# A change to a kernel

A Trainium2 kernel in Tile. Each change is traced through the code before it is run; then its result is given, and at the end why.

## The inputs

From the reference program:

~~~python
D_MODEL = 1024
BATCH = 1
SEQ = 1024
DEPTH = 1
DEC_BATCH = 1
DEC_SEQ = 256
PAST_LEN = 128
D_PLE = 256
D_CONV = D_MODEL // 2
D_RWKV = D_MODEL // 2
HEAD_SIZE = 64
N_HEADS = D_RWKV // HEAD_SIZE
LORA_W = 64
LORA_A = 64
LORA_G = 128
D_FF = 11 * D_MODEL // 4
NORM_EPS = 1e-6
GN_EPS = HEAD_SIZE * 1e-5
IN_SIZES = (D_CONV, D_CONV, D_CONV, D_RWKV, D_RWKV, D_RWKV,
            LORA_W + LORA_A, LORA_W + LORA_A, LORA_G, D_MODEL, D_MODEL)
IN_COLS = sum(IN_SIZES)
kernel_name = 'hybrid_bidir_conv_rwkv7_encoder'
_drawn_inputs = setup_inputs
def setup_inputs(seed: int = 0) -> dict:
    key = jax.random.key(seed)
    ks = iter(jax.random.split(key, 48))
    L = DEPTH
    def nrm(shape, scale):
        return scale * jax.random.normal(next(ks), shape, jnp.float32)
    def gain(shape):
        return 1.0 + nrm(shape, 0.05)
    return {
        'x_prompt': nrm((BATCH, SEQ, D_MODEL), 1.0),
        'x_sample': nrm((DEC_BATCH, DEC_SEQ, D_MODEL), 1.0),
        'p_prompt': nrm((DEPTH, BATCH, SEQ, D_PLE), 1.0),
        'p_sample': nrm((DEPTH, DEC_BATCH, DEC_SEQ, D_PLE), 1.0),
        'norm_mix_pre': gain((L, D_MODEL)),
        'norm_mix_post': gain((L, D_MODEL)),
        'norm_ffn_pre': gain((L, D_MODEL)),
        'norm_ffn_post': gain((L, D_MODEL)),
        'norm_ple_post': gain((L, D_MODEL)),
        'w_in': nrm((L, D_MODEL, IN_COLS), D_MODEL ** -0.5),
        'conv_w': nrm((L, 3, D_CONV), 3 ** -0.5),
        'conv_b': nrm((L, D_CONV), 0.02),
        'w_branch_a': nrm((L, D_CONV, D_MODEL), D_CONV ** -0.5),
        'shift_mu': jax.random.uniform(next(ks), (L, 2, LORA_W + LORA_A), jnp.float32, 0.2, 0.8),
        'decay_w0': -3.0 + nrm((L, 2, D_RWKV), 1.5),
        'decay_w2': nrm((L, 2, LORA_W, D_RWKV), 0.1),
        'iclr_a0': nrm((L, 2, D_RWKV), 0.5),
        'iclr_a2': nrm((L, 2, LORA_A, D_RWKV), LORA_A ** -0.5),
        'gate_g2': nrm((L, LORA_G, D_RWKV), LORA_G ** -0.5),
        'k_k': 0.85 + nrm((L, D_RWKV), 0.05),
        'k_a': 1.0 + nrm((L, D_RWKV), 0.05),
        'r_k': nrm((L, N_HEADS, HEAD_SIZE), 0.1),
        'gn_w': gain((L, D_RWKV)),
        'gn_b': nrm((L, D_RWKV), 0.02),
        'w_branch_b': nrm((L, D_RWKV, D_MODEL), D_RWKV ** -0.5),
        'w_out': nrm((L, D_MODEL, D_MODEL), D_MODEL ** -0.5),
        'w_up': nrm((L, D_MODEL, 2 * D_FF), D_MODEL ** -0.5),
        'ffn_conv_w': nrm((L, 3, 2 * D_FF), 3 ** -0.5),
        'ffn_conv_b': nrm((L, 2 * D_FF), 0.02),
        'w_down': nrm((L, D_FF, D_MODEL), D_FF ** -0.5),
        'w_ple': nrm((L, D_PLE, D_MODEL), D_PLE ** -0.5),
        'w_ple_gate': nrm((L, D_MODEL, D_MODEL), D_MODEL ** -0.5),
    }
def setup_inputs(seed=0):
    import zlib
    import numpy as np
    out = dict(_drawn_inputs(seed))
    spreads = {}
    factors = {'conv_b': 4.466,
     'decay_w2': 3.699,
     'k_k': 3.633,
     'k_a': 3.395,
     'gn_w': 3.322,
     'gn_b': 8.0,
     'ffn_conv_b': 3.845}
    for name, (base, spread) in spreads.items():
        noise = np.random.default_rng([zlib.crc32(name.encode()), seed]).standard_normal(out[name].shape)
        drawn = base * np.exp(spread * noise) if base else spread * noise
        out[name] = __import__('jax').numpy.asarray(drawn.astype(out[name].dtype))
    for name, factor in factors.items():
        out[name] = (out[name] * factor).astype(out[name].dtype)
    return out
~~~

## The kernel

This version passes the check below. Parts that the changes do not touch are left out, as marked.

~~~python
import numpy as np
import concourse.bass as bass
import concourse.tile as tile
from concourse import mybir
F32 = mybir.dt.float32
F32R = mybir.dt.float32r
AF = mybir.ActivationFunctionType
ALU = mybir.AluOpType
PSUM = bass.MemoryType.PSUM
DRAM = bass.MemoryType.DRAM
D = 1024
T = 1280
NT = 10
NCH = 20
DC = 512
# ... lines 16 to 20 left out
OFF = dict(hc=0, b=512, c=1024, r=1536, k=2048, v=2560, zf=3072, zb=3200, gd=3328,
           gc=3456, gr=4480)
C_ID = 0
C_MQ = (128, 192)
C_MS = (256, 320)
C_IND = 384
C_EARLY = C_IND + 32
C_SCAN = C_EARLY
C_BO = C_SCAN + 1300
C_WI = C_BO + 128
C_N = C_WI + 256
def constants():
# ... lines 33 to 37 left out
    c[:, C_MQ[0]:C_MQ[0] + 64] = s <= t
    c[:, C_MS[0]:C_MS[0] + 64] = s < t
    c[:, C_MQ[1]:C_MQ[1] + 64] = s >= t
    c[:, C_MS[1]:C_MS[1] + 64] = s > t
    c[:, C_SCAN:C_SCAN + 1300] = (np.arange(1300) % 65 != 0)[None, :]
    wi = np.zeros((128, 8, 32))
    for r in range(4):
# ... lines 45 to 51 stand in the diff
class B:
    def __init__(self, tc, I, O):
        self.tc, self.nc, self.I, self.O = tc, tc.nc, I, O
    def sb(self, pool, shape, dt=F32, tag=None, bufs=None):
        kw = {} if bufs is None else dict(bufs=bufs)
        return pool.tile(shape, dt, name=tag, tag=tag, **kw)
    def split(self, x, hi, lo, lo_eng=None, hi_eng=None):
        nc = self.nc
        (hi_eng or nc.scalar).copy(hi, x)
        (lo_eng or nc.vector).tensor_tensor(lo, x, hi.bitcast(F32), ALU.subtract)
    def weight(self, pool, src, tag, bufs, lo_eng=None, raws=2, dma=None):
        nc = self.nc
        K, M = src.shape
        kt = K // 128
        raw = self.sb(pool, [128, kt, M], F32, "raw", raws)
        lo = self.sb(pool, [128, kt, M], F32R, tag + "l", bufs)
        hi = self.sb(pool, [128, kt, M], F32R, tag + "h", bufs)
        (dma or nc.sync).dma_start(raw, src.rearrange("(k p) m -> p k m", p=128))
        self.split(raw, hi, lo, lo_eng)
        return hi, lo
    def mm3(self, out, nk, st, mv, start=True, stop=True):
        nc = self.nc
        for k in range(nk):
            sh, sl = st(k)
# ... lines 76 to 84 left out
    def newton(self, pool, ms, s, n, tag, V, R=None):
# ... lines 86 to 101 left out
def build(tc, I, O, dbg=None, upto=99):
    b = B(tc, I, O)
    nc = tc.nc
    sb = b.sb
    V, A, G, PE, SP = nc.vector, nc.scalar, nc.gpsimd, nc.tensor, nc.sync
    def tok(name, i, n=1):
        if i < 8:
# ... lines 109 to 122 stand in the diff
    open_pools = {}
    def pool(name, bufs=1, space=None, side=None, waits=None):
        kw = {}
        if waits is not None:
            kw["reuse_waits"] = waits
        if space is not None:
            kw["space"] = space
        if side is not None:
            kw["side"] = side
        cm = tc.tile_pool(name=name, bufs=bufs, **kw)
        p = cm.__enter__()
        open_pools[id(p)] = cm
        return p
    def close(*ps):
        for p in ps:
# ... lines 138 to 145 stand in the diff
    d_yc = dram([DC, T], "d_yc")
    d_th = [dram([D, T], "d_thc"), dram([D, T], "d_thr")]
    d_x1 = dram([T, D], "d_x1")
    d_u2 = dram([D, 512], "d_u2")
    d_t1 = dram([512, T // 2], "d_t1")
    d_c = dram([2 * (N0 + 2), 128, 512], "d_c")
    d_act = dram([FF, T], "d_act")
    cp = pool("cp")
    cst = sb(cp, [128, C_EARLY], F32, "cst")
    ident = cst[:, C_ID:C_ID + 128]
    ind = cst[:, C_IND:C_IND + 32]
    bon = sb(cp, [128, NT, 8], F32, "bon")
    up = pool("up", side="left")
    U = sb(up, [128, 8, 2, T], F32R, "U")
    class Pin:
        def __init__(self, e):
            self.e = e
        def __getattr__(self, nm):
            f = getattr(self.e, nm)
            return lambda *a, **k: tc.keep_in_program_order(f(*a, **k))
    free = PE, V, A, G, SP
    PE, V, A, G, SP = (Pin(e) for e in free)
    pmm = pool("pmm", 2, PSUM)
    pt = pool("pt", 3, PSUM)
    psm = pool("psm", 1, PSUM)
    wp = pool("wp", 1, side="right")
    wq = pool("wq", 1, side="right")
    pend = sb(wq, [128, 2, 4, NCH], F32, "pend")
    p1 = pool("p1", 1, side="right")
    PADS = (1, 513, 1027)
    SEQP = ((1, 1024), (1027, 256))
    ucm = lambda t0, n: (lambda k: (U[:, k, 0, t0:t0 + n], U[:, k, 1, t0:t0 + n]))
    def w_in(off, m=128):
        return I["w_in"][0, :, off:off + m]
    def mm3(out, st_, mv, k, last):
        (sh, sl), (mh, ml) = st_, mv
        PE.matmul(out, sh, mh, start=k == 0, stop=False)
        PE.matmul(out, sh, ml, start=False, stop=False)
        PE.matmul(out, sl, mh, start=False, stop=k == last)
    sides = []
    soon = []
    def side(fs):
        sides.extend(fs)
    def run_side(n=1000, qs=(soon, sides)):
        for q in qs:
            while q and n > 0:
                q.pop(0)()
                n -= 1
    class Block:
        parts, us, ahead, every = 1, 13.0, 4, 4
# ... lines 196 to 201 left out
        def split(self, _):
            self.w = sb(wp, [128, 8, 128], F32R, "wh", 2), sb(wp, [128, 8, 128], F32R, "wl", 2)
            A.copy(self.w[0], self.raw)
            yield
            self.low.tensor_tensor(self.w[1], self.raw, self.w[0].bitcast(F32), ALU.subtract)
        def units(self):
# ... lines 208 to 210 left out
            for (t0, n), po in zip(TTS, PADS):
                ps = sb(pmm, [128, 512], F32, "mm")[:, 0:n]
                for k in range(8):
                    mm3(ps, (hi[:, k, :], lo[:, k, :]), ucm(t0, n)(k), k, 7)
                    yield n / 512 * 0.65
                self.evac(ps, t0, n, po)
            if self.done:
                self.done()
    class Pair:
        parts, us, ahead, every = 2, 26.0, 36, 2
# ... lines 221 to 226 left out
        def units(self):
            for x in self.blocks:
                x.begin()
            for p, q in ((0, 0), (1, 0), (0, 1), (0, 2), (1, 1), (1, 2)):
                x, (t0, n), po = self.blocks[p], TTS[q], PADS[q]
                ps = sb(pmm, [128, 512], F32, "mm")[:, 0:n]
                for k in range(8):
                    mm3(ps, (x.w[0][:, k, :], x.w[1][:, k, :]), ucm(t0, n)(k), k, 7)
                    yield n / 512 * 0.65
                x.evac(ps, t0, n, po)
                if q == 2:
                    x.done()
    class VBlock:
        parts, us, ahead, every = 4, 52.0, 112, 8
        def __init__(self):
            self.raw, self.w = [], []
        def load(self, p):
            par, kb = p // 2, p % 2
            src = I["w_in"][0, :, OFF["v"]:OFF["v"] + DC].rearrange("(k p) (h q v) -> q k p h v", p=128, q=2, v=64)[par]
            raw = sb(wp, [128, 4, 256], F32, "raw", 2)
            for k in range(4):
                SP.dma_start(raw[:, k, :].rearrange("p (h v) -> p h v", v=64), src[kb * 4 + k])
            self.raw.append(raw)
        def split(self, p):
# ... lines 251 to 256 left out
            A.copy(hi, self.raw[p])
            yield
            V.tensor_tensor(lo, self.raw[p], hi.bitcast(F32), ALU.subtract)
            self.w.append((hi, lo))
        def units(self):
            for par, i2 in [(0, 0), (1, 0)] + [(par, i2) for par in range(2) for i2 in range(1, 5)]:
                ps = sb(pmm, [128, 2, 256], F32, "mm")
                for j in range(2):
                    tk = slice((2 * i2 + j) * 128, (2 * i2 + j + 1) * 128)
                    for k in range(8):
                        hi, lo = self.w[2 * par + k // 4]
                        mm3(ps[:, j, :], (U[:, k, 0, tk], U[:, k, 1, tk]), (hi[:, k % 4, :], lo[:, k % 4, :]), k, 7)
                        if (par, i2, j) == (0, 0, 0) and k in (1, 3):
                            fill.prepare()
# ... lines 271 to 277 stand in the diff
            self.left = left
            self.q = [(x, p) for x in items for p in range(x.parts)]
            self.nl = self.ns = self.planned = 0
            self.early = {}
            self.since = 0.0
        def load_next(self):
            if self.nl < len(self.q):
# ... lines 285 to 316 left out
        def run(self, us):
            self.debt += us
            while self.debt > 0:
                self.step()
        def step(self):
            t = self.unit()
            if t is not None:
                self.debt -= t
                self.since += t
                if self.since > self.pace:
                    run_side(1)
# ... lines 328 to 332 left out
    zs, ks, kks, kns, rs_, S1 = {}, {}, {}, {}, {}, {}
    def z_block(d):
        def begin():
            S1["z", d] = sb(p1, [128, 1284], F32, "t5", 3)
            for c in (0, 1025, 1026, 1283):
                G.memset(S1["z", d][:, c:c + 1], 0.0)
        def ev(ps, t0, n, po):
            A.copy(S1["z", d][:, po:po + n], ps)
        def done():
            z = S1["z", d]
            zw, za = sb(p1, [128, T], F32R, f"zw{d}"), sb(p1, [128, T], F32R, f"za{d}")
            z32 = sb(p1, [128, T], F32, "o5", 4)
# ... lines 345 to 349 left out
            lo, hi = slice(0, 64), slice(64, 128)
            fs += [lambda: A.activation(z32[lo], z32[lo], AF.Tanh),
                   lambda: A.copy(zw[lo], z32[lo]),
                   lambda: V.tensor_tensor(zw[hi], z32[lo], zw[lo].bitcast(F32), ALU.subtract),
                   lambda: A.copy(za[hi], z32[hi]),
                   lambda: V.tensor_tensor(za[lo], z32[hi], za[hi].bitcast(F32), ALU.subtract)]
            side(fs)
            zs[d] = zw, za
        x = Block(OFF["zf" if d == 0 else "zb"], ev, begin, done)
        x.low = G
        return x
    def gd_block():
        def begin():
            S1["g32"] = sb(p1, [128, T], F32, "t5", 3)
        def ev(ps, t0, n, po):
            A.activation(S1["g32"][:, t0:t0 + n], ps, AF.Tanh, scale=0.5)
        def done():
            g = S1["g32"]
            gh, gl = sb(p1b, [128, T], F32R, "k", 2), sb(p1b, [128, T], F32R, "gl")
            S1["g"] = gh, gl
            side([lambda: V.tensor_scalar(g, g, 0.5, 0.5, ALU.mult, ALU.add),
                  lambda: A.copy(gh, g),
                  lambda: V.tensor_tensor(gl, g, gh.bitcast(F32), ALU.subtract)])
        return Block(OFF["gd"], ev, begin, done)
    def g_out(i):
        gh, gl = S1["g"]
        tk = slice(i * 128, (i + 1) * 128)
        ps = sb(pt, [128, DC], F32, "tp")
        mm3(ps, (gh[:, tk], gl[:, tk]), S1["g2"], 0, 0)
# ... lines 379 to 389 stand in the diff
        def ev(ps, t0, n, po):
            A.copy(ks[hp][:, t0:t0 + n], ps)
        def done():
            def square():
                kk = kks[hp] = sb(p1b, [128, T], F32, "kk", 2)
# ... lines 395 to 415 stand in the diff
        def begin():
            rs_[hp] = sb(p1b, [128, T], F32, "gl") if hp % 2 else sb(wq, [128, T], F32, "cvp")
        def ev(ps, t0, n, po):
            A.copy(rs_[hp][:, t0:t0 + n], ps)
        return Block(OFF["r"] + hp * 128, ev, begin)
    def rk_prep(hp):
        def product():
            S1["rkk"] = sb(p1, [128, T], F32, "t5", 3)
            V.scalar_tensor_tensor(S1["rkk"], rs_[hp], pc("r_k", hp), ks[hp], ALU.mult, ALU.mult)
# ... lines 425 to 431 stand in the diff
            for r in range(2):
                SP.dma_start(raw[64 * r:64 * r + 64, w, :], I[nm][0, d])
    def lora_split(d):
        raw, hi, lo = S1["lw", d], sb(p1b, [128, 2, DC], F32R, f"lw{d}h"), sb(p1b, [128, DC], F32R, f"lw{d}l")
        lw.append((hi, lo))
        side([lambda: A.copy(hi, raw)] + [lambda w=w, x=slice(64 * w, 64 * w + 64): V.tensor_tensor(lo[x], raw[x, w], hi[x, w].bitcast(F32), ALU.subtract)
                                          for w in range(2)])
    def lora(d, hp, which):
        hs, rows = slice(hp * 128, (hp + 1) * 128), slice(64 * which, 64 * which + 64)
        run_side()
        ps = sb(psm, [128, 3 * 512], F32, "sm")
        z = zs[d][which]
        for t0, n in TTS:
            PE.matmul(ps[:, t0:t0 + n], lw[d][0][:, which, hs], z[:, t0:t0 + n], start=True, stop=False)
        for t0, n in TTS:
            PE.matmul(ps[:, t0:t0 + n], lw[d][1][rows, hs], z[rows, t0:t0 + n], start=False, stop=True)
        if which == 0:
            L = S1["L"] = sb(p1, [128, NCH, 65], F32, "o5", 4)
            lo = 1 if d == 0 else 0
            z0 = 0 if d == 0 else 64
            G.memset(L[:, :, z0:z0 + 1], 0.0)
            A.activation(L[:, :, lo:lo + 64], ps[:, 0:T].rearrange("p (c t) -> p c t", t=64), AF.Tanh,
                         bias=half[:, 4 * d + hp:4 * d + hp + 1], scale=0.5)
            Lf = L.rearrange("p c t -> p (c t)")
            Lv = Lf if d == 0 else Lf[:, ::-1]
            side([lambda: A.activation(L[:, :, lo:lo + 64], L[:, :, lo:lo + 64], AF.Identity, bias=1.0),
                  lambda: V.tensor_tensor_scan(Lv, cs1[:, 0:1300], Lv, 0.0, ALU.mult, ALU.add)])
        else:
            a = sb(p1, [128, T], F32, "o5", 4)
            A.activation(a, ps[:, 0:T], AF.Tanh, bias=half[:, 8 + 4 * d + hp:8 + 4 * d + hp + 1], scale=0.5)
            side(scaled_inputs(d, hp, S1["L"], a))
    def scaled_inputs(d, hp, L, a):
        S = {}
        inc, prv, end = (slice(1, 65), slice(0, 64), 64) if d == 0 else (slice(0, 64), slice(1, 65), 0)
        ch = lambda t: t.rearrange("p (c t) -> p c t", t=64)
        kk, r, k, kn = kks[hp], rs_[hp], ks[hp], kns[hp]
        def affine():
            S["kd"] = sb(p1, [128, T], F32, "o5", 4)
            A.activation(S["kd"], a, AF.Identity, scale=half[:, 16 + hp:17 + hp], bias=half[:, 20 + hp:21 + hp])
        def inverse():
            S["Pi"] = sb(wq, [128, T], F32, "cvy") if hp < 3 else sb(p1, [128, T], F32, "t5", 3)
            A.activation(ch(S["Pi"]), L[:, :, inc], AF.Exp, scale=EXPC / 2)
        def decay():
            S["P"] = sb(p1, [128, NCH, 65], F32, "o5", 4)
            A.activation(S["P"], L, AF.Exp, scale=-EXPC / 2)
# ... lines 477 to 482 left out
        def q_out():
            q = L.rearrange("p c t -> p (c t)")[:, 0:T]
            V.tensor_tensor(ch(q), ch(r), S["P"][:, :, inc], ALU.mult)
            to_in(d, "q", hp, q)
        def c_out():
            V.tensor_tensor(ch(S["Pi"]), ch(kk), S["P"][:, :, prv], ALU.mult)
            to_in(d, "c", hp, S["Pi"])
            A.copy(pend[:, d, hp, :], S["P"][:, :, end])
        return [affine, lambda: V.scalar_tensor_tensor(a, a, 1.0, kn, ALU.add, ALU.mult),
                lambda: V.tensor_tensor(S["kd"], S["kd"], k, ALU.mult), inverse, decay, k_out, b_out, q_out, c_out]
    cv = {}
    def conv(i):
        def begin_hc():
            cv["p"] = sb(wq, [128, 1284], F32, "cvp")
            for c in (0, 1025, 1026, 1283):
                G.memset(cv["p"][:, c:c + 1], 0.0)
        def begin_b():
            p = cv["p"]
            y = cv["y"] = sb(wq, [128, 1284], F32, "cvy")
            soon.extend([lambda: V.tensor_scalar(y[:, 1:1283], p[:, 1:1283], pc("conv_w", 4 + i), pc("conv_b", i), ALU.mult, ALU.add),
                  lambda: V.scalar_tensor_tensor(y[:, 1:1283], p[:, 0:1282], pc("conv_w", i), y[:, 1:1283], ALU.mult, ALU.add),
                  lambda: V.scalar_tensor_tensor(y[:, 1:1283], p[:, 2:1284], pc("conv_w", 8 + i), y[:, 1:1283], ALU.mult, ALU.add)])
        def ev_hc(ps, t0, n, po):
            A.copy(cv["p"][:, po:po + n], ps)
        def ev_c(ps, t0, n, po):
            V.tensor_tensor(cv["p"][:, po:po + n], ps, cv["p"][:, po:po + n], ALU.mult)
        def ev_b(ps, t0, n, po):
            run_side(3, (soon,))
            V.tensor_tensor(cv["y"][:, po:po + n], ps, cv["y"][:, po:po + n], ALU.mult)
            SP.dma_start(d_yc[i * 128:(i + 1) * 128, t0:t0 + n], cv["y"][:, po:po + n])
        return [Block(OFF["hc"] + i * 128, ev_hc, begin_hc), Block(OFF["c"] + i * 128, ev_c),
                Block(OFF["b"] + i * 128, ev_b, begin_b)]
    def gate(which, j):
# ... lines 516 to 522 stand in the diff
        items += [k_block(hp), r_block(hp)]
    items += [gate(0, 0), gate(1, 0)]
    items[-1].ahead, items[-1].every = 11, 2
    v_block = len(items)
    items.append(VBlock())
    for i in range(4):
        items += conv(i)
    for j in range(1, 8):
        items += [gate(0, j), gate(1, j)]
    left = sum(x.us for x in items)
# ... lines 533 to 536 left out
    class Branch:
        parts, us, ahead, every = 1, 6.4, 2, 3
        def __init__(self, which, j):
            self.which, self.j = which, j
        def load(self, _):
            self.raw = sb(wp, [128, 4, 128], F32, "raw", 2)
            SP.dma_start(self.raw, I[("w_branch_a", "w_branch_b")[self.which]][0, :, self.j * 128:(self.j + 1) * 128].rearrange("(k p) m -> p k m", p=128))
        def split(self, _):
            self.w = sb(wp, [128, 4, 128], F32R, "wh", 2), sb(wp, [128, 4, 128], F32R, "wl", 2)
            A.copy(self.w[0], self.raw)
            yield
            V.tensor_tensor(self.w[1], self.raw, self.w[0].bitcast(F32), ALU.subtract)
        def gate(self):
            if self.which == 0:
                self.th = sb(ab, [128, T], F32, "aj", 3)
            else:
                self.th = sb(wq, [128, T], F32, ("cvy", "cvp")[self.j % 2])
            SP.dma_start(self.th, d_th[self.which][self.j * 128:(self.j + 1) * 128, :])
        def units(self):
            (hi, lo), th, j = self.w, self.th, self.j
            for q, (t0, n) in enumerate(TTS):
                xh, xl = br[self.which][q]
# ... lines 559 to 562 left out
                t = th[:, t0:t0 + n]
                V.scalar_tensor_tensor(t, t, 1.0, ps, ALU.add, ALU.mult)
                if self.which == 1:
                    a, mh, ml = br["a", j].th[:, t0:t0 + n], MG[q][:, j, 0, :], MG[q][:, j, 1, :]
                    side([lambda t=t, a=a: V.tensor_tensor(t, t, a, ALU.add),
                          lambda t=t, mh=mh: A.copy(mh, t),
                          lambda t=t, mh=mh, ml=ml: V.tensor_tensor(ml, t, mh.bitcast(F32), ALU.subtract)])
            if self.which == 0:
                br["a", j] = self
            else:
                run_side()
# ... lines 574 to 577 left out
    class Out:
        ahead, every = 4, 4
        def __init__(self, h, tiles, parts):
            self.h, self.tiles, self.parts, self.raw, self.us = h, tiles, parts, [], 0
        def load(self, p):
            raw = sb(wp, [128, 2, 512], F32, "raw", 2)
            SP.dma_start(raw, I["w_out"][0, p * 256:p * 256 + 256, self.h * 512:self.h * 512 + 512].rearrange("(k p) m -> p k m", p=128))
            self.raw.append(raw)
        def split(self, p):
# ... lines 587 to 590 left out
            A.copy(hi, self.raw[p])
# ... lines 592 to 602 left out
    def half_out(i, h):
        q = min(i // 4, 2)
        tk = slice(i * 128 - TTS[q][0], (i + 1) * 128 - TTS[q][0])
        hs = slice(h * 512, (h + 1) * 512)
        ps = sb(pm4, [128, 512], F32, "m", 6)
# ... lines 608 to 618 left out
        A.activation(ps, ps, AF.Square, accum_out=br["ss", i][:, h:h + 1])
# ... lines 620 to 625 left out
        xs, S = xss[i], {}
# ... lines 627 to 682 left out
    AT = {0: ("a", 0), 1: ("a", 1), 5: ("a", 2), 3: ("a", 3), 4: ("b", 0), 2: ("b", 1), 6: ("b", 2)}
    def sums(dst, i, n, t1, t2):
# ... lines 685 to 695 left out
        def mix():
            V.tensor_tensor(b11, b12, b11, ALU.subtract)
            V.tensor_tensor(b12, b22, b12, ALU.subtract)
            V.tensor_tensor(b22, b22, b11, ALU.subtract)
            V.tensor_tensor(b21, b21, b22, ALU.subtract)
# ... lines 701 to 706 left out
        for which in range(2):
# ... lines 708 to 718 left out
    go = fill.run
# ... lines 720 to 723 left out
    PC, at = {}, 0
# ... lines 725 to 735 left out
    def root(i):
        if i < NT:
            s = S1["s", i] = sb(p0, [128, 1], F32, "s", 3)
            A.activation(s, S1["ms", i], AF.Sqrt)
            S1["rs", i] = b.newton(p0, S1["ms", i], s, 1, f"n0{i % 3}", V if i == 0 else G, V)
    def scale(i):
        if i < NT:
            S1["xs", i] = sb(p0, [128, D], F32, "xs", 2)
            V.scalar_tensor_tensor(S1["xs", i], X0[i], S1["rs", i], gmix, ALU.mult, ALU.mult)
    load_x0(0)
    SP.dma_start(cst[:, 0:128], I["consts"][:, 0:128])
    SP.dma_start(gmix, I["norm_mix_pre"].broadcast_to((128, D)))
# ... lines 748 to 751 left out
    junk = sb(p1, [128, D], F32, "o5", 4)
    warm = sb(p0, [128, 1], F32, "warm")
    G.memset(warm, 1.0)
# ... lines 755 to 766 left out
    for i in range(NT):
# ... lines 768 to 770 left out
        if i == 2:
            SP.dma_start(cst[:, 128:], I["consts"][:, 128:C_EARLY])
            for name, n in (("conv_w", 12), ("conv_b", 4), ("shift_mu", 2), ("decay_w0", 8),
                            ("iclr_a0", 8), ("k_k", 4), ("k_a", 4), ("r_k", 4)):
                ap = I[name]
# ... lines 776 to 782 left out
        for j in range(2):
            ps = sb(pt, [128, 4, 128], F32, "tp")
            for k in range(4):
                PE.transpose(ps[:, k, :], S1["xs", i][:, (4 * j + k) * 128:(4 * j + k + 1) * 128], ident)
            uh = U[:, 4 * j:4 * j + 4, 0, i * 128:(i + 1) * 128]
            A.copy(uh, ps)
            pss.append((ps, uh))
        for j, (ps, uh) in enumerate(pss):
# ... lines 791 to 796 left out
        if i == 6:
            ps = sb(pt, [128, 4, 128], F32, "tp")
            PE.transpose(ps[:, 0, 0:at], prow[0:at, :], ident[0:at, 0:at])
# ... lines 800 to 803 left out
        if i == 6:
            raw = sb(p0, [128, DC], F32, "sm", 1)
            for par in range(2):
                SP.dma_start(raw[:, par * 256:(par + 1) * 256].rearrange("p (h v) -> p h v", v=64),
                             I["gate_g2"][0].rearrange("k (h p v) -> p k h v", p=2, v=64)[par])
        if i == 9:
            S1["g2"] = sb(p1, [128, DC], F32R, "g2h"), sb(p1, [128, DC], F32R, "g2l")
            A.copy(S1["g2"][0], raw)
            V.tensor_tensor(S1["g2"][1], raw, S1["g2"][0].bitcast(F32), ALU.subtract)
        go((0, 0, 0, 2.6, 2.6, 2.6, 2.5, 2.6, 2.6, 2.6)[i])
    close(p0)
    p1b = pool("p1b", 1, side="right")
    cs1 = sb(p1b, [128, 1300], F32, "cs1")
    SP.dma_start(cs1, I["consts"][:, C_SCAN:C_BO])
    def mix(n, jobs):
        for us, j in jobs:
            go(us)
            j()
        fill.until(n + 1)
    fill.until(2)
    lora_load(0)
    lora_load(1)
    fill.pace = 0.6
    js = [(0.7, lambda i=i: g_out(i)) for i in range(NT)]
# ... lines 828 to 843 stand in the diff
    run_side()
    close(p1b, p1, psm, pt)
    pg = pool("pg", 4, PSUM, waits="tile")
    pa = pool("pa", 1, PSUM, waits="tile")
    wg = pool("wg", 1, side="right", waits="tile")
    wk = pool("wk", 1, side="right", waits="tile")
    sb(wk, [128, 8, 128], F32, "K", 1)
    LS = [sb(wk, [128, 3, 8, 64], F32, f"LS{i}") for i in range(4)]
    ZL = {}
    MT = [sb(wk, [128, 8, 64], F32, f"MT{i}") for i in range(2)]
    steps = [(0, g) for g in range(10)] + [(1, g) for g in (7, 6, 5, 4, 3, 2, 1, 0, 9, 8)]
    N = len(steps)
    st = {}
    vv = lambda t, g, par: t[par, g * 128:(g + 1) * 128, :].rearrange("(c t) m -> t c m", c=2)
    u4 = lambda t: t.rearrange("p (h c) t -> p h c t", c=2)
    halves = [slice(0, 64), slice(64, 128)]
    def load_k(n):
# ... lines 861 to 876 stand in the diff
    def load_v(n):
        if n >= N:
            return
        d, g = steps[n]
        SV = st[n]["SV"] = sb(wk, [128, 2, 2, 4, 64], F32, "SV", 2)
        if n in (0, 8, 10, 18):
            for par in range(2):
                V.memset(SV[halves[par], chunks(n)[0], par], 0.0)
        for par in range(2):
            SP.dma_start(SV[halves[1 - par], :, par].rearrange("t c h v -> t c (h v)"), vv(d_v, g, par))
    def a_gram(n, h):
        d, g = steps[n]
        S = st[n]
# ... lines 890 to 894 left out
        K, L, Zl, AT = S["K"], LS[n % 4], ZL[n % 3], S["AT"]
        bc = lambda c: cst[:, c:c + 64].unsqueeze(1).broadcast_to((128, 4, 64))
        MS, MQ = bc(C_MS[d]), bc(C_MQ[d])
        pss = [sb(pg, [128, 4, 128], F32, "g") for par in range(2)]
        us = slice(4 * h, 4 * h + 4)
        for u in range(4):
            for par in range(2):
                rw = halves[par]
                PE.matmul(pss[par][:, u, :], K[rw, 4 * h + u, :], L[rw, par::2 - par, 4 * h + u, :], start=True, stop=True)
        cc, qc = slice(0, 64), slice(64, 128)
        for par in range(2):
            rw, ow, co, qo, ps = halves[par], halves[1 - par], par * 64, (1 - par) * 64, pss[par]
            V.tensor_tensor(AT[rw, us], ps[rw, :, cc], MS[rw], ALU.mult)
            V.tensor_tensor(L[ow, par, us], ps[ow, :, cc], MS[ow], ALU.mult)
            V.tensor_tensor(Zl[:, par, us, qo:qo + 64], ps[:, :, qc], MQ, ALU.mult)
# ... lines 910 to 913 left out
    def a_t(n):
        K, Zl = st[n]["K"], ZL[n % 3]
        pss = [sb(pg, [128, 8, 64], F32, "g") for par in range(2)]
        for u in range(8):
            for par in range(2):
                PE.transpose(pss[par][:, u, :], K[halves[par], u, :], ident[halves[par], halves[par]])
        for par in range(2):
            A.copy(Zl[:, par, :, par * 64:par * 64 + 64], pss[par])
    def load_u(n):
        Ut = st[n]["U"] = sb(wk, [128, 32, 32], F32, "U", 2)
        for r in range(4):
            SP.dma_start(Ut[r * 32:(r + 1) * 32], st[n]["dA"])
        st[n]["W"] = sb(wk, [128, 8, 32], F32, "W", 2)
        SP.dma_start(st[n]["W"], I["consts"][:, C_WI:C_N].rearrange("p (c j) -> p c j", c=8))
    def b_inv(n):
        d, g = steps[n]
        S = st[n]
        Ut = S["U"]
        W = S["W"]
        for i in (range(31) if d == 0 else range(31, 0, -1)):
            cs = slice(0, i // 4 + 1) if d == 0 else slice(i // 4, 8)
            js = slice(i + 1, 32) if d == 0 else slice(0, i)
            nc_, nj = cs.stop - cs.start, js.stop - js.start
            tm = sb(wk, [128, 8, 32], F32, "tm", 1)
            G.tensor_tensor(tm[:, cs, js], W[:, cs, i:i + 1].broadcast_to((128, nc_, nj)),
                            Ut[:, i:i + 1, js].broadcast_to((128, nc_, nj)), ALU.mult)
            G.tensor_tensor(W[:, cs, js], W[:, cs, js], tm[:, cs, js], ALU.add)
    def quads(d):
        b1, b2 = (0, 1) if d == 0 else (1, 0)
        c1, c2 = slice(b1 * 32, b1 * 32 + 32), slice(b2 * 32, b2 * 32 + 32)
        r1 = [slice(par * 64 + b1 * 32, par * 64 + b1 * 32 + 32) for par in range(2)]
        r2 = [slice(par * 64 + b2 * 32, par * 64 + b2 * 32 + 32) for par in range(2)]
        return c1, c2, r1, r2
    def b_out(n):
        W = st[n]["W"]
        dW = st[n]["dW"] = dr.tile([32, 32, 32], F32, name="dW", tag="dW", bufs=2)
        for r in range(4):
            SP.dma_start(dW.rearrange("u (c r) j -> r u c j", r=4)[r], W[r * 32:(r + 1) * 32])
    def b_back(n):
        d, g = steps[n]
        Mt, dW = MT[n % 2], st[n]["dW"]
# ... lines 955 to 958 left out
        for par in range(2):
# ... lines 960 to 966 left out
        for par in range(2):
            V.transpose(Dm[r1[par]], MT[n % 2][r1[par], :, c1])
    def b_x2(n):
        d, g = steps[n]
        S = st[n]
        c1, c2, r1, r2 = quads(d)
        ps = sb(pg, [128, 4, 128], F32, "g")[:, 0:2, :].rearrange("p a (b j) -> p (a b) j", j=32)
# ... lines 974 to 977 left out
        for par in range(2):
# ... lines 979 to 981 left out
        S, Mt = st[n], MT[n % 2]
        c1, c2, r1, r2 = quads(d)
        ps = sb(pg, [128, 4, 128], F32, "g")[:, 0:2, :].rearrange("p a (b j) -> p (a b) j", j=32)
# ... lines 985 to 987 left out
        for par in range(2):
# ... lines 989 to 991 left out
    def c_p1(n, ci):
        S, c = st[n], chunks(n)[ci]
        SV, L = S["SV"], LS[n % 4]
        ps1 = sb(pa, [128, 4, 64], F32, "p1")
        for hp in range(4):
# ... lines 997 to 1002 left out
        S, c = st[n], chunks(n)[ci]
        Sc = S["Sc"] = sb(wk, [128, 4, 64], F32, "Sc", 1)
        for par in range(2):
            A.copy(Sc[halves[par]], S["SV"][halves[par], c, par])
    def c_sa(n, ci):
        S, c = st[n], chunks(n)[ci]
        SV, Mt, L = S["SV"], MT[n % 2], LS[n % 4]
        ps2 = sb(pa, [128, 4, 64], F32, "p1")
        psy = S["psy"] = sb(pa, [128, 4, 64], F32, "y")
        for hp in range(4):
# ... lines 1013 to 1018 left out
        for par in range(2):
# ... lines 1020 to 1022 left out
        S, order = st[n], chunks(n)
# ... lines 1024 to 1027 left out
            ps3 = sb(pa, [128, 4, 64], F32, "p1")
# ... lines 1029 to 1037 left out
        for hp in range(4):
# ... lines 1039 to 1048 left out
    for t, nm in ((gnw, "gn_w"), (gnb, "gn_b")):
        for par in range(2):
# ... lines 1051 to 1056 left out
        for t, src in zip(t4, (d_y[0], d_y[1], d_v, d_g)):
# ... lines 1058 to 1122 left out
    def gap(us, g=0):
# ... lines 1124 to 1178 left out
    pt = pool("pt3", 2, PSUM)
    ab = pool("ab", 1, side="right")
    pair = lambda nm, n: (sb(ab, [128, 4, n], F32R, nm + "h"), sb(ab, [128, 4, n], F32R, nm + "l"))
    br[0] = [pair(f"yc{q}", n) for q, (t0, n) in enumerate(TTS)]
    br[1] = [pair(f"ob{q}", n) for q, (t0, n) in enumerate(TTS)]
    def stage_yc(i):
        yc = sb(ab, [128, T], F32, "aj", 3)
        SP.dma_start(yc, d_yc[i * 128:(i + 1) * 128, :])
        fs = []
        for q, (t0, n) in enumerate(TTS):
            fs += [lambda q=q, t0=t0, n=n: A.copy(br[0][q][0][:, i, :], yc[:, t0:t0 + n]),
                   lambda q=q, t0=t0, n=n: V.tensor_tensor(br[0][q][1][:, i, :], yc[:, t0:t0 + n], br[0][q][0][:, i, :].bitcast(F32), ALU.subtract)]
# ... lines 1191 to 1194 left out
    go(4.0)
    fill.pace = 0.3
    side(ycs[0] + [lambda: ycs.append(stage_yc(3))] + ycs[1] + [lambda: load_ob(0, 2)] + ycs[2] + [lambda: load_ob(2, 2)])
    side([lambda i=i: ycs[3][i]() for i in range(6)] + rest(group_norm(gl_g, gl_t)) + [lambda: load_ob(4, 4)])
    obs = {}
    def load_ob(i, n):
        while n > 0:
            if i < 4 or i == 6:
                o = sb(ab, [128, T], F32, "aj", 3) if i < 4 else sb(wq, [128, T], F32, "cvp")
                w, ts = 2, (o[:, 0:512], o[:, 512:1024])
            else:
                w, ts = 1, (sb(wq, [128, DC], F32, "gth", 2) if i > 7 else sb(wg, [128, DC], F32, ("gnw", "gnb")[i % 2]),)
            for j, t in enumerate(ts):
# ... lines 1208 to 1210 left out
    def stage_ob(i):
        q = min(i // 4, 2)
        tk = slice(i * 128 - TTS[q][0], (i + 1) * 128 - TTS[q][0])
        ps = sb(pt, [128, 4, 128], F32, "tp")
        for k in range(4):
            PE.transpose(ps[:, k, :], obs[i][:, k * 128:(k + 1) * 128], ident)
        hi, lo = (t[:, :, tk] for t in br[1][q])
        A.copy(hi, ps)
        V.tensor_tensor(lo, ps, hi.bitcast(F32), ALU.subtract)
    fill.until(first_branch)
    run_side()
    fill.pace = 0.6
    close(up)
    gp = pool("gp", 1, side="left")
    fcol = sb(gp, [128, 176], F32, "fcol")
    MGb = sb(gp, [128, 8, 2, 256], F32R, "MGb")
    ga, gb = pool("ga", 1, side="left"), pool("gb", 1, side="left")
    MG += [sb(ga, [128, 8, 2, 512], F32R, "MG0"), sb(gb, [128, 8, 2, 512], F32R, "MG1"), MGb]
# ... lines 1229 to 1235 stand in the diff
            br["i", 0, 1].gate()
        if i == 3:
            br["i", 0, 2].gate()
        if i == 7:
            br["i", 1, 1].gate()
        go(0.9)
# ... lines 1242 to 1244 left out
    SP.dma_start(gpost, I["norm_mix_post"].broadcast_to((128, D)))
    SP.dma_start(gffn, I["norm_ffn_pre"].broadcast_to((128, D)))
    fill.until(first_out)
    close(pt)
# ... lines 1249 to 1258 left out
    TILES = (slice(0, 4), slice(4, 10))
# ... lines 1260 to 1262 left out
    def load_up(v):
        if v < NV:
            raws[v] = []
            for vb in range(2):
                c = (visits[v][0] + vb * NK) * 128
                src = I["w_up"][0, :, c:c + 128].rearrange("(k p) m -> p k m", p=128)
                if v == 2 and vb == 0:
                    raws[v].append(S2)
# ... lines 1271 to 1273 left out
                SP.dma_start(r, src)
                raws[v].append(r)
    def left(g, between=lambda: None):
# ... lines 1277 to 1288 left out
        A.copy(c[:, 0], x)
# ... lines 1290 to 1297 left out
    def block(v, i):
        hi, lo = blocks[v, i] = sb(wp, [128, 8, 128], F32R, "wh", 2), sb(wp, [128, 8, 128], F32R, "wl", 2)
        if isinstance(raws[v][i], list):
            for h, r in enumerate(raws[v][i]):
# ... lines 1302 to 1415 left out
    ps = sb(pmm, [128, 512], F32, "mm")
# ... lines 1417 to 1422 left out
    gr = pool("gr", 1, side="left", waits="tile")
    gb = pool("gb0", 1, side="left", waits="tile")
# ... lines 1425 to 1441 left out
    u5 = pool("u5", 1, side="right", waits="tile")
# ... lines 1443 to 1457 left out
    one, two = lambda: run_side(1), lambda: run_side(2)
    for v in range(N0):
        for at in plain(v, one):
# ... lines 1461 to 1473 left out
        for at in plain(v, two):
# ... lines 1475 to 1501 left out
    for v in range(NP, NV):
# ... lines 1503 to 1513 left out
        if v == NV - 3:
            close(gb)
            gb = pool("gd", 1, side="left", waits="tile")
# ... lines 1517 to 1528 left out
    p5 = pool("p5", 1, side="right", waits="tile")
# ... lines 1530 to 1594 left out
    M = {}
# ... lines 1596 to 1618 left out
            ps = sb(pm, [128, 4, 128], F32, "tp", 2)[:, 0:n]
# ... lines 1620 to 1666 left out
        for h, ps in enumerate(pss):
# ... lines 1668 to 1714 left out
def kernel(**inputs):
# ... lines 1716 to 1718 left out
    arrays, I, O = {}, {}, {}
    for name in _INS:
        a = np.ascontiguousarray(inputs[name])
        arrays[f"in_{name}"] = a
        I[name] = nc.dram_tensor(f"in_{name}", a.shape, mybir.dt.from_np(a.dtype), kind="ExternalInput").ap()
    c = constants()
    arrays["in_consts"] = c
    I["consts"] = nc.dram_tensor("in_consts", c.shape, F32, kind="ExternalInput").ap()
    for name, shape in _OUTS:
        O[name] = nc.dram_tensor(f"out_{name}", shape, F32, kind="ExternalOutput").ap()
# ... lines 1729 to 1732 left out
~~~

## The check

Each version is built for the chip and then run in the instruction-level simulator with its race detector on. The run must end, and the outputs must be finite and agree with the reference within bounds. A version can fail by a data race, a semaphore race, a deadlock, NaN or inf, wrong values, a read of memory that it has not written, or a refusal by the build. The simulator fills memory that was never written with NaN and refuses most reads of bytes that still belong to an earlier tile. Tile gives a tile its slot at its first write; tiles of one tag take their slots in the order in which the code first writes them, while other ready work may be reordered; a deadlock over slots is found when the kernel is built.

## Change 1, to the kernel above

~~~diff
--- before.py
+++ after.py
@@ -45,7 +45,7 @@
         for cc in range(8):
             wi[r * 32:(r + 1) * 32, cc, 4 * cc + r] = 1
     c[:, C_WI:C_WI + 256] = wi.reshape(128, 256)
-    c[:, C_BO:C_BO + 128] = p[:, None] // 64 == p[None, :] // 64
+    c[:, C_BO:C_BO + 128] = p[:, None] % 32 == p[None, :] // 64
     c[:64, C_IND] = 1
     c[64:, C_IND + 1] = 1
     return c
@@ -109,14 +109,7 @@
             return I[name + "_prompt"][0, i * 128:(i + n) * 128, :]
         return I[name + "_sample"][0, (i - 8) * 128:(i - 8 + n) * 128, :]
     def to_in(d, nm, hp, t):
-        if nm in ("c", "q"):
-            x = 128 * (nm == "q")
-            SP.dma_start(d_cq[d][hp * 128:(hp + 1) * 128, :, x:x + 128], t.rearrange("p (g t) -> p g t", t=128))
-            return
-        dst = d_bk[d].rearrange("m g (c x) -> m (g c) x", c=2)
-        for par in range(2):
-            rows, x = 64 * par, 64 * (par if nm == "b" else 1 - par)
-            SP.dma_start(dst[hp * 128 + rows:hp * 128 + rows + 64, :, x:x + 64], t[rows:rows + 64].rearrange("p (c t) -> p c t", t=64))
+        SP.dma_start(d_in[nm, d][hp * 128:(hp + 1) * 128, :], t)
     def dump(name, ap):
         if dbg is not None and name in dbg:
             SP.dma_start(dbg[name], ap)
@@ -138,8 +131,7 @@
             open_pools.pop(id(p)).__exit__(None, None, None)
     dr = pool("dr", 1, DRAM)
     dram = lambda shape, tag: dr.tile(shape, F32, name=tag, tag=tag)
-    d_bk = [dram([DC, NT, 256], f"d_bk{d}") for d in range(2)]
-    d_cq = [dram([DC, NT, 256], f"d_cq{d}") for d in range(2)]
+    d_in = {(nm, d): dram([DC, T], f"d_{nm}{d}") for nm in "bkcq" for d in range(2)}
     d_v, d_g = dram([2, T, 256], "d_v"), dram([2, T, 256], "d_g")
     d_y = [dram([2, T, 256], f"d_y{d}") for d in range(2)]
     d_ob = dram([T, DC], "d_ob")
@@ -271,7 +263,7 @@
                         yield 0.33
                 vt = sb(wq, [128, 2, 256], F32, "gth", 2)
                 A.copy(vt, ps)
-                SP.dma_start(d_v[par, i2 * 256:(i2 + 1) * 256, :].rearrange("(j p) m -> p j m", p=128), vt)
+                A.dma_start(d_v[par, i2 * 256:(i2 + 1) * 256, :].rearrange("(j p) m -> p j m", p=128), vt)
     class Fill:
         def __init__(self, items, left):
             self.items, self.at, self.cur, self.debt, self.pace = items, 0, None, 0.0, 0.9
@@ -379,11 +371,12 @@
         gt = sb(wq, [128, DC], F32, "gth", 2)
         A.copy(gt, ps)
         SP.dma_start(d_g[:, tk, :].rearrange("q t m -> t q m"), gt.rearrange("t (q m) -> t q m", q=2))
-    def by_head(x):
+    def head_sums(x, w):
         ps = sb(pt, [128, 512], F32, "tp")
-        for i in range(NT):
-            PE.matmul(ps[:, 2 * i:2 * i + 2], x[:, i * 128:(i + 1) * 128], ind[:, 0:2], start=True, stop=True)
-        return ps[:, 0:2 * NT].rearrange("p (i q) -> p i q", q=2)
+        for i, t in enumerate(range(0, T, w)):
+            n = min(w, T - t)
+            PE.matmul(ps[32 * i:32 * i + 32, 0:n], ind, x[:, t:t + n], start=True, stop=True)
+        return ps
     def k_block(hp):
         def begin():
             ks[hp] = sb(p1b, [128, T], F32, "k", 2)
@@ -395,21 +388,19 @@
                 A.activation(kk, ks[hp], AF.Identity, scale=pc("k_k", hp))
                 S1["kk2"] = sb(p1, [128, T], F32, "t5", 3)
                 A.activation(S1["kk2"], kk, AF.Square)
-            side([square])
+            soon.append(square)
         return Block(OFF["k"] + hp * 128, ev, begin, done)
     def kk_sum(hp):
-        run_side()
-        r = S1["rn"] = sb(p1, [128, NT, 2], F32, "rn")
-        V.tensor_scalar(r, by_head(S1["kk2"]), 1e-24, None, ALU.max)
+        run_side(1, (soon,))
+        ps, r = head_sums(S1["kk2"], 320), S1["kk2"][:, 0:320]
+        V.tensor_scalar(r, ps[:, 0:320], 1e-24, None, ALU.max)
         V.reciprocal(r, r)
-        rb = S1["kk2"].rearrange("p (i q c) -> p i q c", q=2, c=64)
-        side([lambda i=i, n=n: A.copy(rb[:, i:i + n], r[:, i:i + n].unsqueeze(3).broadcast_to((128, n, 2, 64)))
-              for i, n in ((0, 5), (5, 5))])
     def kk_norm(hp):
         run_side()
         ps = sb(psm, [128, 3 * 512], F32, "sm")
-        for i in range(NT):
-            PE.transpose(ps[:, i * 128:(i + 1) * 128], S1["kk2"][:, i * 128:(i + 1) * 128], ident)
+        for i, lo, n in ((0, 0, 320), (1, 320, 192), (2, 640, 320), (3, 960, 64), (1, 512, 128), (3, 1024, 256)):
+            rows = slice(32 * i, 32 * i + 32)
+            PE.matmul(ps[:, lo:lo + n], S1["sel"][rows], S1["kk2"][rows, lo - 320 * i:lo - 320 * i + n], start=True, stop=True)
         kns[hp] = sb(p1, [128, T], F32, "t5", 3)
         V.scalar_tensor_tensor(kns[hp], ps[:, 0:T], -0.5, kks[hp], ALU.mult, ALU.mult)
     def r_block(hp):
@@ -425,7 +416,18 @@
         side([product])
     def bonus(hp):
         run_side()
-        V.tensor_copy(bon.rearrange("p i (q h) -> p i q h", q=2)[:, :, :, hp], by_head(S1["rkk"]))
+        ps, y = head_sums(S1["rkk"], 384), S1["rkk"]
+        side([lambda: A.copy(y[:, 0:128], ps[:, 0:128]), lambda: A.copy(y[0:96, 128:384], ps[0:96, 128:384])])
+    def bonus_t(hp):
+        run_side()
+        ps = sb(pt, [128, 4, 128], F32, "tp")
+        bv = bon.rearrange("p i (q h) -> p i q h", q=2)[:, :, :, hp]
+        for j in range(3):
+            n = 4 if j == 0 else 3
+            PE.transpose(ps[:, j, 0:32 * n], S1["rkk"][0:32 * n, j * 128:(j + 1) * 128], ident[0:32 * n, 0:32 * n])
+        for j in range(3):
+            n = 4 if j == 0 else 3
+            V.tensor_copy(bv[:, j::3], ps[:, j, 0:32 * n].rearrange("p (q x) -> p q x", x=32)[:, :, 0:2])
     def lora_load(d):
         raw = S1["lw", d] = sb(p1, [128, 2, DC], F32, "o5", 4)
         for w, nm in enumerate(("decay_w2", "iclr_a2")):
@@ -516,7 +518,7 @@
         def ev(ps, t0, n, po):
             t = sb(wq, [128, 512], F32, "gth", 2)
             A.activation(t[:, 0:n], ps, AF.Tanh, scale=0.5)
-            SP.dma_start(d_th[which][j * 128:(j + 1) * 128, t0:t0 + n], t[:, 0:n])
+            A.dma_start(d_th[which][j * 128:(j + 1) * 128, t0:t0 + n], t[:, 0:n])
         return Block(OFF["gc" if which == 0 else "gr"] + j * 128, ev)
     items = [Pair(z_block(0), z_block(1)), gd_block()]
     for hp in range(4):
@@ -828,16 +830,18 @@
     for d in range(2):
         js.insert(3 + 4 * d, (0.7, lambda d=d: lora_split(d)))
     mix(2, [(3.0, run_side)] + js)
+    sel = S1["sel"] = sb(p1, [128, DC], F32, "g2h")[:, 0:128]
+    SP.dma_start(sel, I["consts"][:, C_BO:C_WI])
     fill.pace = 0.85
     rates = lambda d, hp: [(0.9, lambda: lora(d, hp, 0)), (1.5, lambda: lora(d, hp, 1))]
     for hp in range(4):
         if hp > 0:
             rk_prep(hp - 1)
-            mix(2 + 2 * hp, rates(0, hp - 1) + [(8.5, lambda: bonus(hp - 1))])
+            mix(2 + 2 * hp, rates(0, hp - 1) + [(5.5, lambda: bonus(hp - 1)), (2.5, lambda: bonus_t(hp - 1))])
         mix(3 + 2 * hp, (rates(1, hp - 1) if hp > 0 else [(2.4, run_side)])
-            + [(3.0, lambda: kk_sum(hp)), (5.0, lambda: kk_norm(hp))])
+            + [(1.6, lambda: kk_sum(hp)), (5.5, lambda: kk_norm(hp))])
     rk_prep(3)
-    for us, j in rates(0, 3) + [(6.0, lambda: bonus(3)), (0.9, lambda: lora(1, 3, 0)), (2.6, lambda: lora(1, 3, 1))]:
+    for us, j in rates(0, 3) + [(4.5, lambda: bonus(3)), (1.5, lambda: bonus_t(3)), (0.9, lambda: lora(1, 3, 0)), (2.6, lambda: lora(1, 3, 1))]:
         go(us)
         j()
     go(8.0)
@@ -861,16 +865,22 @@
         if n < N:
             d, g = steps[n]
             st[n] = dict(K=sb(wk, [128, 8, 128], F32, "K", 1))
-            (A if n == 0 else SP).dma_start(st[n]["K"].rearrange("p (h c) x -> p h (c x)", c=2), d_bk[d][:, g, :].rearrange("(h p) x -> p h x", p=128))
+            K = st[n]["K"].rearrange("p (h c) x -> p h c x", c=2)
+            for par in range(2):
+                for c in range(2):
+                    for nm in "bk":
+                        x = 64 * (par if nm == "b" else 1 - par)
+                        src = d_in[nm, d][:, (2 * g + c) * 64:(2 * g + c + 1) * 64].rearrange("(h p) t -> p h t", p=128)
+                        (G if n == 0 else SP).dma_start(K[halves[par], :, c, x:x + 64], src[halves[par]])
     def load_l(n):
         if n < N:
             d, g = steps[n]
-            src = d_cq[d][:, g, :].rearrange("(h p) x -> p h x", p=128)
+            c, q = (d_in[nm, d][:, g * 128:(g + 1) * 128].rearrange("(h p) x -> p h x", p=128) for nm in "cq")
             L = [LS[n % 4][:, i].rearrange("p (h c) t -> p h (c t)", c=2) for i in range(3)]
-            e = A if n == 0 else SP
+            e = G if n == 0 else SP
             for par in range(2):
-                e.dma_start(L[par][halves[par]], src[halves[par], :, 0:128])
-            e.dma_start(L[2], src[:, :, 128:256])
+                e.dma_start(L[par][halves[par]], c[halves[par]])
+            e.dma_start(L[2], q)
     load_k(0)
     load_l(0)
     load_l(1)
@@ -1229,7 +1239,7 @@
     br["i", 0, 0].gate()
     load_ob(8, 2)
     br["i", 1, 0].gate()
-    go(1.5)
+    go(4.0)
     for i in range(NT):
         stage_ob(i)
         if i == 1:
~~~

### Trace

1. Hunks in order.
- `constants`: the `C_BO` block becomes `p[:, None] % 32 == p[None, :] // 64`.
- `to_in` and the `dram` lines: `d_bk` and `d_cq` give way to eight tiles `d_in[nm, d]` of [512, 1280], one plain DMA per call.
- The `d_v` and `d_th` stores move from SP to the ACT queue.
- `by_head` becomes `head_sums`: four matmuls into partitions `32*i` of one "tp" tile.
- `square` moves from `sides` to `soon`.
- `kk_sum` drains one `soon` entry instead of everything and writes into `kk2[:, 0:320]`. Tag "rn" goes.
- `kk_norm`: six matmuls with `sel` rows 0, 32, 64, 96 into "sm".
- `bonus` and the new `bonus_t`: copies into `rkk`, three transposes into "tp".
- `sel`: a new tile of tag "g2h", loaded by DMA.
- Pacing numbers change.
- `load_k` and `load_l` read `d_in`, from GpSimd at n = 0.

2. Is `kk2` written before `kk_sum` reads it? `done` of `k_block(hp)` appends `square` to `soon`. With `items` = Pair, gd, k0, r0, k1, ..., item 2 + 2·hp is `k_block(hp)`. `mix(2 + 2*hp)` ends in `fill.until(3 + 2*hp)`, and `mix(2, ...)` does so for hp = 0. In `mix(3 + 2*hp)` `run_side` runs first (directly for hp = 0, inside `lora` otherwise), with `qs=(soon, sides)`. The body of `until` is left out; the passing version relied on the identical position for `done`. With `done` past, `square` has run before `kk_sum`.

3. What does dropping the full `run_side()` in `kk_sum` lose? The `scaled_inputs(1, hp-1)` entries stay queued. They use "o5", "cvy" and `kks[hp-1]`, `kns[hp-1]`, not `kk2`. `kk_norm` begins with `run_side()`, so they are traced before `kns[hp]` takes its "t5" slot. The "t5" tiles alive at once are `kns[hp-1]`, `kk2`, and `rkk` or `kns[hp]`: three of three. `rkk` now lives until `bonus_t`, which precedes `kk_norm`. At hp = 3 the tail holds `kns[3]`, `rkk` and `Pi`; `kk2` was last read in `kk_norm(3)`. Earlier `square` moves the first write of `kk` (tag "kk", 2 slots) forward: `kk[hp]` needs the slot of `kk[hp-2]`, whose last reader `c_out` was drained by `kk_norm(hp-1)`. Slots suffice.

4. `head_sums(kk2, 320)`: t = 0, 320, 640, 960, n = 320 each. Stationary `ind` is [128, 32], so M = 32 and the outputs are partitions 0-31, 32-63, 64-95, 96-127, columns 0:320 of one bank. Each has `start=True` in its own quadrant and nothing accumulates. All four use the full 128 rows, so they are column tiles, which may share a bank. Row 32i holds the sum for head 0, row 32i+1 for head 1; only two columns of `ind` are set in the printed lines. `max(…, 1e-24)` and the reciprocal leave at most 1e24, finite. `r` overwrites `kk2[:, 0:320]` after the matmul reads, a write-after-read on one tile that Tile orders.

5. `sel`: row p, column m is 1 when p % 32 == m // 64. In rows 32i..32i+31, local row 0 selects columns 0-63 and local row 1 selects columns 64-127; the other rows multiply 1e24 by zero and add 0. Output partition m therefore gets the reciprocal of its head. Source columns `lo - 320*i`: 0:320, 0:192, 0:320, 0:64, 192:320, 64:320, all inside 0:320. Output columns 0:320, 320:512, 640:960, 960:1024, 512:640, 1024:1280 cover 0:1280 once. The arithmetic matches the old broadcast and transpose. The slot: "g2h" has one buffer of [128, 512] four-byte elements, and the last reader `g_out(9)` is traced inside `mix(2)`, before the DMA.

6. Which banks do those six matmuls write, and from which row tile? "sm" is 1536 fp32 columns, three banks of 512. K = 32, and both operands start at partition `32*i`, so i is the row tile.
- Matmul 1: row tile 0, columns 0:320, bank 0.
- Matmul 2: row tile 1, columns 320:512, bank 0.
- Matmul 3: row tile 2, columns 640:960, bank 1.
- Matmul 4: row tile 3, columns 960:1024, bank 1.
- Matmul 5: row tile 1, columns 512:640, bank 1.
- Matmul 6: row tile 3, columns 1024:1280, bank 2.
M = 128, so each writes all four quadrants. Matmuls 1 and 2 are neighbours on TensorE, in different row tiles, writing the same bank and quadrants; 3, 4 and 5 likewise with row tiles 2, 3, 1.

7. Does anything keep them apart? The Trainium skill, page "PSUM — Partial Sum Buffer", states that different row tiles must not access one bank at the same time, that software has to synchronise them, and that two such writes raise the collision error. The Trainium skill, page "TensorE: Matmul & The Clock Gate", states that matmuls start and end in program order but that those in distinct row groups run concurrently, a few nanoseconds apart. `Pin` gives `keep_in_program_order`, which is queue order only. All six write one tile `ps`, and two TensorE instructions on one tile receive no semaphore from Tile. No line in the loop waits. The `pss` pairs in `a_gram` and `a_t` show the form that avoids this: one PSUM tile per row half. The second matmul loop of `lora` uses a single `rows` for all its matmuls, and its change from full rows is a change of tile size, a different case from two 32-row tiles side by side. The conflict stands, first in `kk_norm(0)`.

8. `bonus`: w = 384 gives t = 0, 384, 768, 1152 with n = 384, 384, 384, 128. The copies read `ps[:, 0:128]` and `ps[0:96, 128:384]`, exactly the written region. In `bonus_t`, block j of quadrant q is token tile 3q + j; `bv[:, j::3]` has 4, 3, 3 entries, matching n. The transposes all start at partition 0 with 128 or 96 rows. The three copies are on VectorE alone, after the transposes. Indices agree.

9. `load_k`: the old layout put b at `64*par` and k at `64*(1-par)` inside chunk `2g + c`; the new `x` and source slice repeat it. Eight DMAs fill all of K: 2 halves × 2 chunks × 2 names, disjoint. g = 9, c = 1 reads columns 1216:1280. `load_l` reads columns `g*128:(g+1)*128` of c and q as before. `d_in` are pool tiles written by `to_in` for both directions and all hp before these loads. Plain fp32 copies are legal from GpSimd and from ACT, so the moved stores are sound; they read `vt` and `t` under Tile's tracking. `sel` reuses a slot and "rn" is gone, so SBUF does not grow.

10. Weighing. Values, slots, coverage and DRAM layout close. The one fault found is the unsynchronised pair of row-tile writes into bank 0, then bank 1, in `kk_norm`, present on every schedule since the matmuls are adjacent. A refusal of an operand at partition 96 is possible but rests on no printed line. The forecast is a PSUM bank conflict reported as a data race.

Verdict before the run: it fails with a data race (chance of passing: 27 in 100).

### Result

The version failed with a data race.

~~~text
PsumBankConflict: PSUM bank conflict (core 0): PE WRITE(sm_1012) and the earlier PE WRITE(sm_1012) both use PSUM bank 5, partitions 0-31, and nothing orders them: the earlier instruction is PE instruction #449 and engine PE is only synchronized with PE instructions through #424. PSUM collision: two Tensor Engine matmuls from different row tiles (stationary operands at SBUF partitions 0 and 32, tiling mode 32x128) write the same PSUM bank quadrant (partitions 0-127 and 0-127) without ordering. The PE array runs different row tiles of one tiling mode concurrently; on trn2 this is NRT error 1004 (PSUM_COLLISION) at 4 or more fp32 columns per matmul and silently wrong sums at 1-2 columns.
Prior Instruction I-1013 :  PE Matmult wait:S[DVE_49]>=72 out=[dt.float32@sm_1012_set:[[1536, 128], [1, 320]]] in=[dt.float32@t5_956_set:[[1280, 32], [1, 320]], dt.float32@g2h_944_set:[[512, 32], [1, 128]]] start_tensor_calc=True stop_tensor_calc=True tile_size=(32, 128) tile_position=(0, 0) 
Current Instruction I-1014 :  PE Matmult out=[dt.float32@sm_1012_set+320:[[1536, 128], [1, 192]]] in=[dt.float32@t5_956_set+40960:[[1280, 32], [1, 192]], dt.float32@g2h_944_set+16384:[[512, 32], [1, 128]]] start_tensor_calc=True stop_tensor_calc=True tile_size=(32, 128) tile_position=(32, 0) 
~~~

## Trying a fix

Steps 6 and 7 found this: instructions I-1013 and I-1014 are matmuls 1 and 2 of `kk_norm`, at `tile_position` (0, 0) and (32, 0), both writing `sm_1012` in bank 5. A repair must give each of the three banks only one row tile.

~~~diff
--- before.py
+++ after.py
@@ -393,13 +393,15 @@
     def kk_sum(hp):
         run_side(1, (soon,))
-        ps, r = head_sums(S1["kk2"], 320), S1["kk2"][:, 0:320]
-        V.tensor_scalar(r, ps[:, 0:320], 1e-24, None, ALU.max)
-        V.reciprocal(r, r)
+        ps = head_sums(S1["kk2"], 512)
+        for m, cs in ((96, slice(0, 256)), (64, slice(256, 512))):
+            r = S1["kk2"][0:m, cs]
+            V.tensor_scalar(r, ps[0:m, cs], 1e-24, None, ALU.max)
+            V.reciprocal(r, r)
     def kk_norm(hp):
         run_side()
         ps = sb(psm, [128, 3 * 512], F32, "sm")
-        for i, lo, n in ((0, 0, 320), (1, 320, 192), (2, 640, 320), (3, 960, 64), (1, 512, 128), (3, 1024, 256)):
+        for i, n in enumerate((512, 512, 256)):
             rows = slice(32 * i, 32 * i + 32)
-            PE.matmul(ps[:, lo:lo + n], S1["sel"][rows], S1["kk2"][rows, lo - 320 * i:lo - 320 * i + n], start=True, stop=True)
+            PE.matmul(ps[:, 512 * i:512 * i + n], S1["sel"][rows], S1["kk2"][rows, 0:n], start=True, stop=True)
         kns[hp] = sb(p1, [128, T], F32, "t5", 3)
         V.scalar_tensor_tensor(kns[hp], ps[:, 0:T], -0.5, kks[hp], ALU.mult, ALU.mult)
~~~

With chunks of 512, row tile i writes only bank i of `sm`, so no bank meets two row tiles. `head_sums` fills 96 partitions of columns 0:256 and 64 partitions of columns 256:512; the two `kk_sum` passes read exactly those. No tile grows. Because the build finished, a slot deadlock is unlikely, but the run stopped early: a fault in `bonus_t`, the `d_in` loads or left-out code could still show. Chance of passing: 85 in 100.

The patched version passed the check.

The patched version passed, though it was not run on a chip. The patch cures the fault: the row tiles stay unordered but no longer share a bank. It gives up the 320-column split: `kk_sum` now takes two `tensor_scalar` and `reciprocal` pairs. "A repair must give each of the three banks only one row tile" is too strong, since a wait between the writes would also do. No hunk was tested alone.

## Why change 1 failed

The Trainium skill, page "PSUM — Partial Sum Buffer", gives the deciding rule: different row tiles must not write one bank at once, and software must separate them. Before the change, each `PE.transpose` in `kk_norm` used all 128 rows, so there was no second row tile.

A run on a chip would go wrong too. That page records error 1004 at 4 or more fp32 columns per matmul, and the reported pair writes 320 and 192.

The trace in hindsight. Steps 6 and 7 decided it, naming the pair that was reported. Their "bank 0" is counted within the tile; the message counts banks of PSUM.

Step 2 rested on the left-out body of `until`. Step 7's remark on `lora` cited no page; the message's "of one tiling mode" supports it. Step 10's doubt about an operand at partition 96 is settled: the failing version was built with one. The second conflict, among matmuls 3 to 5, was not reported, and the patched version has no such group.

To carry over. When a change adds matmuls with 32-row or 64-row operands starting at different partitions, map each output's columns to 512-column banks. No two row tiles of one tiling mode may share a bank quadrant without a wait or an explicit drain between their writes, and program order on TensorE is neither.
